# A change to a kernel

A Trainium2 kernel in raw Bass. Each change is traced through the code before it is run; then its result is given, and at the end why.

## The inputs

From the reference program:

~~~python
D_MODEL = 1024
BATCH = 1
SEQ = 512
DEPTH = 2
GRID_W = 64
CTX_LEN = 256
EPS = 1e-6
F_GROUPS = 4
F_GROUP_DIM = D_MODEL // 16
F_WIDTH = F_GROUPS * F_GROUP_DIM
M_HEADS = 4
M_HEAD_DIM = 3 * D_MODEL // 32
M_WIDTH = M_HEADS * M_HEAD_DIM
M_CHUNK = 64
K_CONV = 5
A_HEADS = 4
A_NOPE = 64
A_ROPE = 32
A_V = 3 * D_MODEL // 32
A_WIDTH = A_HEADS * A_V
Q_LORA = D_MODEL // 4
KV_LORA = D_MODEL // 8
Q_BLOCK = 128
ROPE_THETA = 10000.0
MLP_HIDDEN = 4 * D_MODEL
IN_WIDTHS = (F_WIDTH, M_WIDTH, M_WIDTH, M_WIDTH, M_WIDTH, 4 * M_HEADS, Q_LORA, KV_LORA, A_ROPE)
IN_WIDTH = F_WIDTH + 4 * M_WIDTH + 4 * M_HEADS + Q_LORA + KV_LORA + A_ROPE
MIX_WIDTH = F_WIDTH + M_WIDTH + A_WIDTH
HEAD_DIM = 64
A_Q_HEADS = 8
A_KV_HEADS = 2
B_GROUPS = ((128, 1), (512, 4), (2048, 16))
B_HEADS = 4
N_B = len(B_GROUPS)
D_FF = 4 * D_MODEL
A_Q_W = A_Q_HEADS * HEAD_DIM
A_KV_W = A_KV_HEADS * HEAD_DIM
B_W = B_HEADS * HEAD_DIM
IN_W = sum(IN_SIZES)
_drawn_inputs = setup_inputs
def setup_inputs(seed=0):
    out = dict(first_inputs(seed))
    for name, value in second_inputs(seed + 1).items():
        if name != "x":
            out[name + "_2"] = value
    return out
def setup_inputs(seed=0):
    import zlib
    import numpy as np
    out = dict(_drawn_inputs(seed))
    spreads = {}
    factors = {'g_norm1': 8.0,
     'g_norm2': 4.667,
     'g_mlstm': 8.0,
     'g_q_norm': 8.0,
     'g_kv_norm': 8.0,
     'g_final': 3.007,
     'g_mix_2': 4.308,
     'q_norm_a_2': 8.0,
     'k_norm_a_2': 8.0,
     'q_norm_b_2': 8.0,
     'k_norm_b_2': 8.0}
    for name, (base, spread) in spreads.items():
        noise = np.random.default_rng([zlib.crc32(name.encode()), seed]).standard_normal(out[name].shape)
        drawn = base * np.exp(spread * noise) if base else spread * noise
        out[name] = __import__('jax').numpy.asarray(drawn.astype(out[name].dtype))
    for name, factor in factors.items():
        out[name] = (out[name] * factor).astype(out[name].dtype)
    return out
~~~

## The kernel

This version passes the check below. Parts that the changes do not touch are left out, as marked.

~~~python
from contextlib import ExitStack, contextmanager
import concourse.bass as bass
from concourse import mybir
P = 128
D = 1024
KC = D // P
S = 512
C = 256
T_ALL = S + C
NT = S // P
NTC = T_ALL // P
EPS = 1e-6
# ... lines 13 to 35 left out
class Tally:
# ... lines 37 to 45 left out
    def next(self, key, k=1):
        self.count[key] = self.count.get(key, 0) + k
        return self._value(key)
    def now(self, key, more=0):
        return self._value(key) + more
# ... lines 51 to 68 left out
def segments(n):
    return [(0, S)] if n == S else [(0, S), (S, n)]
def program(nc, io, per_pass):
    with ExitStack() as ctx:
        def sb(name, shape, dt=F32):
            return ctx.enter_context(nc.sbuf_tensor(name, shape, dt))
        def sem(name):
            return ctx.enter_context(nc.semaphore(name))
        x = sb("x", [P, KC, T_ALL])
        h_hi = sb("h_hi", [P, KC, T_ALL], F32R)
        h_lo = sb("h_lo", [P, KC, T_ALL], F32R)
# ... lines 80 to 86 left out
        ones = sb("ones", [P, P])
        prm = sb("prm", [P, PCOLS])
        cact = sb("cact", [P, 4, KC, 2])
        mod = sb("mod", [P, 48, 2])
        gain = sb("gain", [P, 2, KC, 2])
# ... lines 92 to 95 left out
        pp = [ctx.enter_context(nc.psum_tensor(f"pair{i}", [P, PAIR_COLS], F32)) for i in range(4)]
        H32, U32 = h_hi[:].bitcast(F32), u_hi[:].bitcast(F32)
# ... lines 98 to 100 left out
        def area(off, *shape, parts=P):
            n = 1
            for s in shape:
                n *= s
            assert off + n <= ARENA, (off, shape)
            v = arena[0:parts, off:off + n]
            if len(shape) == 2:
                v = v.rearrange("p (a b) -> p a b", b=shape[1])
            if len(shape) == 3:
                v = v.rearrange("p (a b c) -> p a b c", b=shape[1], c=shape[2])
            return v
# ... lines 112 to 114 left out
        tile_used = sem("tile_used")
        job_act = sem("job_for_act")
# ... lines 117 to 123 left out
        const_in = {n: sem(f"const_in_{n}") for n in ("start", "fourier", "mla", "gqa", "dilated", "prm")}
        mod_in = [sem(f"mod_in{i}") for i in range(MOD_FIRST)]
        mod_used = sem("mod_used")
        act_dve = sem("act_dve")
        act_pool = sem("act_pool")
        act_pe = sem("act_pe")
        dve_act = sem("dve_act")
        dve_pe = sem("dve_pe")
# ... lines 132 to 139 left out
        sq_free = sem("square_free")
        rope_done = sem("rope_done")
# ... lines 142 to 149 left out
        head_w = sem("head_weights_in")
        out_done = sem("out_done")
# ... lines 152 to 158 stand in the diff
        maxt = sem("max_transposed")
        maxt_sb = sem("max_rows_in_sbuf")
        st_ready = sem("scores_t_ready")
        st_probs = sem("probs_t_in_sbuf")
# ... lines 163 to 176 left out
        fold_first = [area(MOD_FIRST * KC * 256 + 8 * KC * 2 + i * S, 2, 256) for i in range(MOD_FIRST // 2)]
        fold_ring = [area(4 * T_ALL + i * S, 2, 256) for i in range(MOD_RING)]
# ... lines 179 to 186 stand in the diff
        f_v = area(1536, NTC, 512)
        f_c = area(8 * T_ALL, 2, NT, S)
# ... lines 189 to 241 left out
        g_sq = [area(GR0 + i * S, S) for i in range(2)]
        g_qg = [area(GR0 + (2 + i) * S, S) for i in range(2)]
        g_r = [area(GR0 + (4 + i) * S, S) for i in range(2)]
# ... lines 245 to 271 left out
        def head_units(n_q, q, k, v, scale, dv, chunks_ctx, p, pt, y):
            out = []
            for i in range(n_q):
                ctx_q = i >= NT
                keys = [(S, T_ALL)] if ctx_q else [(0, S), (S, T_ALL)]
# ... lines 277 to 289 left out
        def bank(b):
            return pp[b // 2][:, (b % 2) * S:(b % 2 + 1) * S]
# ... lines 292 to 360 left out
            with t.loop(n_tiles // 2, "tiles") as i:
# ... lines 362 to 370 left out
        def _(pe):
            t = Tally(pe, "pe", per_pass)
            pe.sem_inc(tile_used, 2)
            pe.sem_inc(mod_used, MOD_FIRST)
            pe.sem_inc(pv_done, 2)
            pe.sem_inc(st_used, 3)
            pe.sem_inc(dl_used, 3)
            def barrier():
                pe.drain().then_inc(phase, 1)
                pe.wait_ge(phase, t.next(phase, 4))
                pe.sem_inc(phase_seen, 1)
            def take_pair(p):
                pe.wait_ge(pair_free[p], t.next(pair_free[p]))
            def pair_read(p):
                pe.wait_ge(pair_free[p], t.now(pair_free[p], 1))
            def tile():
                slot = t.tile % 2
                t.tile += 1
                pe.wait_ge(w_lo_done, t.next("w_pe") + 2)
                return w_hi[slot], w_lo[slot]
            def passes(w, r):
                return ((w[0], r[0]), (w[0], r[1]), (w[1], r[0]))
            def feature_job(w, kc, rows, c0, m, width, rhs, n, p, signal, k_wait=None):
                take_pair(p)
                for k in range(kc):
                    if k_wait:
                        k_wait(k)
                    for i, (a, b) in enumerate(passes(w, rhs)):
                        for lo, hi in segments(n):
                            mm = pe.matmul(pp[p][0:m, lo:hi], a[0:rows, k * width + c0:k * width + c0 + m],
# ... lines 401 to 411 stand in the diff
                for at, tok in toks:
                    for k in range(KC):
                        for i, (a, b) in enumerate(passes(H, w)):
                            mm = pe.matmul(pp[p][:, at:at + m], a[:, k, tok], b[:, k * width + c0:k * width + c0 + m],
                                           start=(k == 0 and i == 0), stop=(k == KC - 1 and i == 2))
                mm.then_inc(signal, 1)
            def mod_column(tiles, i, at):
                return pp[3][:, bass.ds(i * (4 * tiles) + (S + at), 2)]
            def folded_products(tiles, i, s, sums, vectors):
# ... lines 421 to 425 left out
            def first_mod():
                pe.wait_ge(dve_pe, t.next(dve_pe))
                pe.sem_inc(phase_seen, 1)
                with t.loop(MODT // MOD_FIRST, "mod") as i:
                    for s in range(MOD_FIRST):
                        if s % 2:
                            pe.wait_ge(dve_pe, t.next(dve_pe))
                            folded_products(MOD_FIRST, i, s, fold_first[s // 2], 2)
                            continue
# ... lines 435 to 438 left out
                                               cact[:, 0, k, :], start=(k == 0), stop=(k == KC - 1))
                        mm.then_inc(mod_used, 1)
# ... lines 441 to 447 stand in the diff
                j = 0
                for _ in range(tiles):
                    w = tile()
                    if j == 0:
                        pair_read(0)
                        pair_read(1)
                    for c in range(per_tile):
                        feature_job(w, kc, rows, c * P, P, c_wide, U, n, j % 2,
                                    tile_used if c == per_tile - 1 else job_dve)
                        j += 1
# ... lines 458 to 466 stand in the diff
                        first = (lambda k: pe.wait_ge(hid_lo, t.next(hid_lo) + 2)) if half == 0 and c == 0 else None
                        feature_job(w, 4, P, c * P, P, 512, U, n, c % 2, tile_used if c == 3 else job_dve, first)
# ... lines 469 to 472 left out
            def mlp(n, layer):
                mlp_group(n, layer, 0, True)
                with t.loop(HID // GRP - 2, f"mlp{layer}") as i:
                    mlp_group(n, layer, i + 1, False)
# ... lines 477 to 485 stand in the diff
                nt = n // P
                for i in range(nt):
                    tok = slice(i * P, (i + 1) * P)
                    plain_job(i % 2, [(pp[i % 2][:, c * 256:(c + 1) * 256], f_pf[:, c, tok], f_b, True, True)
                                      for c in range(2)], job_dve)
                pair_read(0)
                pair_read(1)
# ... lines 493 to 501 left out
            def mlstm(n):
# ... lines 503 to 512 left out
                pe.wait_ge(dve_pe, t.next(dve_pe))
                for p, src in ((0, gi), (1, ga)):
# ... lines 515 to 517 left out
                    mm.then_inc(job_dve if p == 0 else job_act, 1)
# ... lines 519 to 523 left out
                def turn_output():
                    pe.wait_ge(dve_pe, t.next(dve_pe))
# ... lines 526 to 530 left out
                for h in range(MH):
                    for d in range(2):
                        pe.wait_ge(dve_pe, t.next(dve_pe))
# ... lines 534 to 541 left out
                    pe.wait_ge(dve_pe, t.next(dve_pe, 2))
# ... lines 543 to 604 left out
            def mla(n):
# ... lines 606 to 620 left out
                for h in range(MH):
# ... lines 622 to 633 left out
                    mm.then_inc(job_act, 1)
                    pair_read(0)
                    pair_read(1)
                    pe.wait_ge(dve_pe, t.next(dve_pe))
                    attend(head_units(n // P, a_qt, a_kt, a_vh, 96 ** -0.5, AV, True, a_p, a_pt, a_y))
                pe.wait_ge(yt_free, t.now(yt_free, 1))
                out_proj(MH, 96, n, 2, 4, 512)
            def bank_product(w, c0, width, slot, signal, k_wait=None):
                take_pair(slot)
                for k in range(KC):
                    if k_wait:
                        k_wait(k)
                    for i, (a, b) in enumerate(passes(w, H)):
                        mm = pe.matmul(bank(slot), a[:, k * width + c0:k * width + c0 + P], b[:, k, 0:S],
                                       start=(k == 0 and i == 0), stop=(k == KC - 1 and i == 2))
                mm.then_inc(signal, 1)
            def bank_rope(slot, sq, qg):
                pair_read(slot)
                take_pair(2)
                pe.matmul(bank(2), b_blk, sq, start=True, stop=True).then_inc(job_act, 1)
                take_pair(3)
                pe.matmul(bank(3), b_perm, qg, start=True, stop=True).then_inc(job_dve, 1)
            def gqa():
                for p in range(4):
                    pair_read(p)
                def values(w, i, slot, signal):
                    take_pair(slot)
                    for a in range(2):
                        for k in range(KC):
                            for n, (x_, w_) in enumerate(passes(H, w)):
                                mm = pe.matmul(bank(slot)[:, a * P:(a + 1) * P], x_[:, k, (2 * i + a) * P:(2 * i + a + 1) * P],
                                               w_[:, k * 256 + P:(k + 1) * 256],
                                               start=(k == 0 and n == 0), stop=(k == KC - 1 and n == 2))
                    mm.then_inc(signal, 1)
                def maxima(j):
                    pe.wait_ge(rope_done, t.next(rope_done) + 2)
                    halves = gqa_halves(j)
                    for i in range(NT):
                        pe.wait_ge(max_done, t.next(max_done))
                        for n in range(len(halves[0][0])):
                            for kv in range(2):
                                q, k = halves[kv][0][n]
                                mm = pe.matmul(bank(4 + 2 * (i % 2) + kv), q[:, i * P:(i + 1) * P], k,
                                               start=(n == 0), stop=(n == len(halves[0][0]) - 1))
                        mm.then_inc(max_scores, 1)
                def scores(s):
# ... lines 680 to 688 left out
                    for kv in range(2):
                        nm, sel = halves[kv][1]
                        mm = pe.matmul(bank(2 * (s % 2) + kv), sel, nm, start=False, stop=True)
                    mm.then_inc(st_ready, 1)
                def outputs(s):
# ... lines 694 to 696 left out
                        pe.wait_ge(st_free, t.next(st_free))
                    for kv in range(2):
# ... lines 699 to 721 stand in the diff
                for s in range(4 * NT + 1):
                    if s < 4 * NT:
# ... lines 724 to 726 left out
                pe.wait_ge(st_free, t.now(st_free, 2))
            def dilated():
                barrier()
                pe.wait_ge(const_in["dilated"], t.next("dilated", 32))
# ... lines 731 to 752 left out
                def maxima(n, b):
                    if n != 1:
                        pe.wait_ge(rope_done, t.next(rope_done, 2) + 2)
                    take_unit(b)
                    scores(n, b, False).then_inc(dl_scores, 1)
# ... lines 758 to 789 left out
                def values(w, g, i):
                    take_pair(i)
                    for a in range(2):
                        tok = slice((2 * i + a) * P, (2 * i + a + 1) * P) if g == 0 else slice(2 * i + a, S, NT)
                        for k in range(KC):
                            for n, (x_, w_) in enumerate(passes(H, w)):
                                mm = pe.matmul(bank(i)[:, a * 256:(a + 1) * 256], x_[:, k, tok],
                                               w_[:, k * 256:(k + 1) * 256],
                                               start=(k == 0 and n == 0), stop=(k == KC - 1 and n == 2))
                    mm.then_inc(tile_used if i else job_act, 1)
# ... lines 800 to 889 left out
        def _(act):
            t = Tally(act, "act", per_pass)
            for p in range(4):
                act.sem_inc(pair_free[p], 1)
            act.sem_inc(st_probs, 2)
            def barrier():
                act.drain().then_inc(phase, 1)
                act.wait_ge(phase, t.next(phase, 4))
                act.sem_inc(phase_seen, 1)
            def finish(ins, *signals):
                ins.then_inc(own_act, 1)
                act.wait_ge(own_act, t.next(own_act))
                for s in signals:
                    act.sem_inc(s, 1)
            def split():
                slot = t.tile % 2
                t.tile += 1
                act.wait_ge(raw_in[slot], t.next(raw_in[slot], 16))
                act.wait_ge(tile_used, t.next("split"))
                act.activation(w_hi[slot][:], raw[slot][:], ACT.Copy).then_inc(w_hi_done, 1)
            def job(last=False):
                if last:
                    act.wait_ge(tile_used, t.now("split", 1))
                else:
                    act.wait_ge(job_act, t.next(job_act))
            def rsqrt_mean(out, psum, width, p, to=act_dve):
                finish(act.activation(out, psum, ACT.Ln, bias=eps[0:out.shape[0], 0:1], scale=1.0 / width),
                       *([pair_free[p]] if p is not None else []))
                act.activation(out, out, ACT.Exp, scale=-0.5).then_inc(to, 1)
# ... lines 919 to 923 left out
            def first_mod():
                act.dma_start(prm[:], io["prm"][0]).then_inc(const_in["prm"], 16)
                act.wait_ge(const_in["start"], 48)
                act.activation(cexp, cvec, ACT.Exp, scale=-1.0).then_inc(act_dve, 1)
                with t.loop(MODT // MOD_FIRST, "mod") as i:
# ... lines 929 to 931 left out
                            act.wait_ge(mod_used, used)
                            load_mod(0, mod_first, i, s)
# ... lines 934 to 940 stand in the diff
                        square(j, n)
                barrier()
                if early:
                    early()
                job()
                if which is None:
# ... lines 947 to 961 stand in the diff
                    act.wait_ge(mod_folded, t.next(mod_folded))
                    load_mod(layer + 1, mod_ring, i, s)
                def group(i, last):
# ... lines 965 to 967 left out
                    for half in range(2):
                        split()
                        if half:
                            load(0)
                        for c in range(2):
# ... lines 973 to 975 left out
                            act.activation(u_hi[:, 2 * half + c, 0:n], m_r[c][:, 0:n], ACT.Square).then_inc(hid_hi, 1)
# ... lines 977 to 982 left out
                if layer < 3:
                    act.dma_start(prm[:], io["prm"][layer + 1]).then_inc(const_in["prm"], 16)
# ... lines 985 to 990 left out
            def fourier_constants():
                act.dma_start(arena[:, 8 * T_ALL:8 * T_ALL + F_CONST], io["fconst"]).then_inc(const_in["fourier"], 16)
            def fourier(n):
# ... lines 994 to 997 left out
                for c in range(2):
                    job()
                    act.activation(u_hi[:, c, 0:n], pp[c][:, 0:n], ACT.Copy).then_inc(act_dve, 1)
                split()
            def mlstm(n):
# ... lines 1003 to 1014 left out
                act.activation(ga, ga, ACT.Ln, bias=ones[0:36, 0:1]).then_inc(act_dve, 1)
# ... lines 1016 to 1024 left out
                act.activation(emc.rearrange("p a b -> p (a b)"), pp[1][:, 0:NTC * 36], ACT.Exp).then_inc(pair_free[1], 1)
# ... lines 1026 to 1041 left out
                for h in range(MH):
# ... lines 1043 to 1060 left out
                    for j in range(NTC):
# ... lines 1062 to 1066 left out
                        for d in range(2):
                            row = 32 * d + h
                            for src, lo, hi in decay_parts(j, d, ctx_q):
                                ins = act.activation(dec[d][j % 2][:, lo:hi], src[:, lo:hi], ACT.Exp,
                                                     bias=ac[:, j, row:row + 1])
# ... lines 1072 to 1076 left out
            def attend(units, dest):
                m = len(units)
                for k in steps(units):
                    if 0 <= k - 4 < m and units[k - 4]["end"]:
                        job()
                        psum, hi, _, _ = dest(k - 4)
                        act.activation(hi, psum, ACT.Copy).then_inc(act_dve, 1)
                    if k < m:
# ... lines 1085 to 1087 left out
                        act.activation(u["p"][:, u["lo"]:u["hi"]], src[:, u["lo"]:u["hi"]], ACT.Exp,
                                       bias=nbc[:, k % 8:k % 8 + 1], scale=u["scale"],
# ... lines 1090 to 1095 left out
            def mla(n, layer):
                barrier()
                act.dma_start(arena[0:96, 5376:6400], io["mrope"]).then_inc(const_in["mla"], 16)
                act.dma_start(a_hw, io["headw"][layer * MH]).then_inc(head_w, 16)
                split()
                for c in range(2):
                    job(last=c == 1)
                    finish(act.activation(a_cq[:, c, 0:n], pp[c][:, 0:n], ACT.Copy), pair_free[c])
                    act.activation(a_sq[:, c, 0:n], a_cq[:, c, 0:n], ACT.Square).then_inc(act_dve, 1)
# ... lines 1105 to 1109 left out
                act.activation(a_sq[:, 0, :], a_ckv, ACT.Square).then_inc(pair_free[1], 1)
# ... lines 1111 to 1127 left out
            def rope_scaled(slot, col, qg, sq):
                act.wait_ge(rope_done, t.next(rope_done))
                act.activation(qg, bank(slot), ACT.Copy, scale=prm[:, col:col + 1]).then_inc(act_pool, 1)
                act.activation(sq, bank(slot), ACT.Square).then_inc(pair_free[slot], 1)
            def rope_root(out):
                job()
                rsqrt_mean(out, bank(2), 64, 2)
            def gqa():
                act.dma_start(arena[:, 0:B0], io["brope"][0]).then_inc(const_in["gqa"], 16)
                act.activation(g_sel, ident[:], ACT.Copy)
                def scaled(i, slot, last):
                    job(last=last)
                    rope_scaled(slot, PKA if i == 0 else PQA, g_qg[i % 2], g_sq[i % 2])
                def values(i, slot, last):
                    job(last=last)
                    src = bank(slot)[:, 0:2 * P].rearrange("p (a b) -> p a b", b=P)
                    act.activation(g_va[0][:, 2 * i:2 * i + 2, 0:64], src[:, :, 0:64], ACT.Copy)
                    act.activation(g_va[1][:, 2 * i:2 * i + 2, 64:128], src[:, :, 64:128], ACT.Copy)\
# ... lines 1146 to 1163 stand in the diff
                def sums(j):
                    act.wait_ge(st_used, t.now("st_base") + 4 * (j + 1) + 3)
                    act.activation(g_sum[0:64, :], bank(4 + 2 * (j % 2))[64:128, :], ACT.Copy)
                    act.activation(g_sum[64:128, :], bank(5 + 2 * (j % 2))[0:64, :], ACT.Copy).then_inc(act_dve, 1)
                def high(j):
                    act.wait_ge(dve_act, t.next(dve_act))
                    act.activation(u6_hi[:, j, :], g_y[j % 2], ACT.Copy).then_inc(act_dve, 1)
# ... lines 1171 to 1182 left out
            def dilated():
                barrier()
                act.dma_start(arena[:, 0:B0], io["brope"][1]).then_inc(const_in["dilated"], 16)
                act.dma_start(d_mask, io["mask"]).then_inc(const_in["dilated"], 16)
# ... lines 1187 to 1191 left out
                def values(g, i):
                    job(last=i == 1)
                    for a in range(2):
                        src = bank(i)[:, a * 256:(a + 1) * 256].rearrange("p (r h d) -> p r h d", r=2, h=2)
                        ins = act.activation(d_v[:, 4 * g + 2 * i + a, :, :].rearrange("p r (h d) -> p r h d", h=3)[:, :, 0:3:2, :],
                                             src, ACT.Copy)
                    ins.then_inc(pair_free[i], 1)
                def shifts():
                    act.wait_ge(dve_act, t.next(dve_act))
                    act.activation(d_nat[64:66, :], d_nat[0:2, :], ACT.Copy)
                    act.activation(d_res[64:66], d_res[0:2], ACT.Copy).then_inc(dl_shift, 1)
                def probs(pr, n, b):
# ... lines 1204 to 1206 left out
                    finish(act.activation(d_p[(4 * pr + n) % 3][:, :, 0:k], dil_unit(b)[:, :, 0:k], ACT.Exp,
                                          scale=64 ** -0.5),
                           dl_probs, *((pair_free[2], pair_free[3]) if b else (dl_unit_free,)))
                def sums():
                    act.wait_ge(dl_used, t.next(dl_used, 4) + 3)
                    act.activation(d_sum[0:64], halves(bank(6)[64:128, :]), ACT.Copy)
                    act.activation(d_sum[64:128], halves(bank(7)[0:64, :]), ACT.Copy).then_inc(act_dve, 1)
                def high(pr):
                    act.activation(halves(u6_hi[:, 4 + pr, :]), d_y[pr], ACT.Copy).then_inc(act_dve, 1)
# ... lines 1216 to 1271 left out
            act.dma_start(cvec.rearrange("p a b c -> p (a b c)"), io["cv"]).then_inc(const_in["start"], 16)
# ... lines 1273 to 1294 left out
        def _(dve):
            t = Tally(dve, "dve", per_pass)
            dve.sem_inc(w_lo_done, 2)
            dve.sem_inc(sq_free, 2)
            dve.sem_inc(decay_free, 2)
            dve.sem_inc(num_free, 1)
            dve.sem_inc(yt_free, 1)
            dve.sem_inc(rope_done, 2)
            dve.sem_inc(max_done, 2)
            dve.sem_inc(st_free, 2)
            dve.sem_inc(dl_unit_free, 1)
            dve.sem_inc(dl_out_free, 1)
            dve.sem_inc(mod_folded, MOD_RING)
            def barrier():
                dve.drain().then_inc(phase, 1)
                dve.wait_ge(phase, t.next(phase, 4))
                dve.sem_inc(phase_seen, 1)
            def finish(ins, *signals):
                ins.then_inc(own_dve, 1)
                dve.wait_ge(own_dve, t.next(own_dve))
                for s in signals:
                    dve.sem_inc(s, 1)
            def split():
                slot = t.tile % 2
                t.tile += 1
                t.next("split")
                dve.wait_ge(w_hi_done, t.next(w_hi_done))
                dve.tensor_tensor(w_lo[slot][:], raw[slot][:], w_hi[slot][:].bitcast(F32), ALU.subtract)\
                   .then_inc(w_lo_done, 1)
            def job(last=False):
                if last:
                    dve.wait_ge(tile_used, t.now("split", 1))
                else:
                    dve.wait_ge(job_dve, t.next(job_dve))
            def heard(k=1):
                dve.wait_ge(act_dve, t.next(act_dve, k))
            def residual(j, n, p, which, squares=False):
                for s, (a, b) in enumerate(segments(n)):
                    ins = dve.scalar_tensor_tensor(x[:, j, a:b], pp[p][:, a:b], mod[:, 16 + 24 * which + j, s:s + 1],
                                                   x[:, j, a:b], ALU.mult, ALU.add)
# ... lines 1335 to 1338 left out
                if j:
                    add_square(j - 1, n)
# ... lines 1341 to 1352 stand in the diff
                    split()
                    for c in range(per_tile):
# ... lines 1355 to 1357 left out
            def fold(layer, s, w, sums, vectors, signal):
                dve.wait_ge(mod_in[s], t.next(mod_in[s], 16))
                dve.sem_inc(phase_seen, 1)
# ... lines 1361 to 1379 left out
            def set_mod(tiles):
                dve.wait_ge(const_in["prm"], t.next("prm", 16))
                dve.wait_ge(mod_used, t.next(mod_used, tiles) + MOD_FIRST)
# ... lines 1383 to 1387 left out
            def norm(n, which=None, fresh=False):
                if fresh:
                    for j in range(KC):
                        if which == 0 and t.count.get("first", 0) == 0:
                            dve.sem_inc(x_done, 1)
# ... lines 1393 to 1395 left out
                heard()
                if which is None:
                    for j in range(KC):
                        finish(dve.scalar_tensor_tensor(x[:, j, 0:n], x[:, j, 0:n], gfin[:, j:j + 1], n_r[:, 0:n],
# ... lines 1400 to 1419 stand in the diff
                        dve.wait_ge(mod_used, t.next(mod_used) + MOD_FIRST - MOD_RING)
                        fold(layer + 1, s, mod_ring[s], fold_ring[s], 2 if layer == 0 else 1, mod_folded)
                def group(last):
                    for half in range(2):
                        split()
                        for c in range(2):
                            if 2 * half + c < MOD_RING:
                                ring_fold(2 * half + c)
                            dve.wait_ge(hid_hi, t.next(hid_hi))
                            dve.wait_ge(hid_full, t.next(hid_full) + 2)
                            dve.tensor_tensor(u_lo[:, 2 * half + c, 0:n], m_f[c][:, 0:n], U32[:, 2 * half + c, 0:n],
                                              ALU.subtract).then_inc(hid_lo, 1)
# ... lines 1432 to 1452 left out
            def mlstm(n):
# ... lines 1454 to 1478 left out
                ins.then_inc(dve_pe, 1)
# ... lines 1480 to 1563 left out
            def attend(units, dest):
                m = len(units)
                for k in steps(units):
                    if 0 <= k - 4 < m and units[k - 4]["end"]:
                        heard()
                        psum, _, hi32, lo = dest(k - 4)
                        dve.tensor_tensor(lo, psum, hi32, ALU.subtract).then_inc(yt_free, 1)
# ... lines 1571 to 1580 left out
                        dve.tensor_scalar(nbc[:, c:c + 1], mxc[:, c:c + 1], -u["scale"], None, ALU.mult)\
                           .then_inc(bias_done, 1)
                    if 0 <= k - 2 < m:
# ... lines 1584 to 1587 left out
                        dve.tensor_scalar(u["y"][:, u["y_col"]:u["y_col"] + u["dv"]], pp[3][:, 0:u["dv"]],
                                          rrc[:, c:c + 1], None, ALU.mult).then_inc(y_done, 1)
            def mla(n):
# ... lines 1591 to 1593 left out
                dve.tensor_tensor(a_acc[:, 0:n], a_sq[:, 0, 0:n], a_sq[:, 1, 0:n], ALU.add).then_inc(dve_pe, 1)
# ... lines 1595 to 1604 left out
                dve.wait_ge(const_in["mla"], t.next("mla", 16))
                dve.tensor_copy(a_kt[R, S:T_ALL], pp[1][R, S:T_ALL])
                dve.tensor_tensor(a_t1[R, :], pp[1][R, 0:S], a_cos[R, :], ALU.mult).then_inc(pair_free[1], 1)
                job(last=True)
                finish(dve.tensor_tensor(a_t2[R, :], pp[0][R, 0:S], a_sin[R, :], ALU.mult), pair_free[0])
                dve.tensor_tensor(a_kt[R, 0:S], a_t1[R, :], a_t2[R, :], ALU.add).then_inc(dve_pe, 1)
                for h in range(MH):
# ... lines 1612 to 1614 left out
                    dve.tensor_tensor(a_t1, pp[0][0:96, 0:S], a_cos, ALU.mult).then_inc(pair_free[0], 1)
                    job()
                    finish(dve.tensor_tensor(a_t2, pp[1][0:96, 0:S], a_sin, ALU.mult), pair_free[1])
                    dve.tensor_tensor(a_qt[:, 0:S], a_t1, a_t2, ALU.add).then_inc(dve_pe, 1)
                    attend(head_units(n // P, a_qt, a_kt, a_vh, 96 ** -0.5, AV, True, a_p, a_pt, a_y), mla_dest(h, n))
                out_proj(n, 2, 4, squares=True)
            def bank_rope(tm, qc, root, hi, lo, source, back):
                job()
                finish(dve.tensor_tensor(tm, bank(3), b_sin, ALU.mult), pair_free[3])
                dve.wait_ge(pool_dve, t.next(pool_dve))
                finish(dve.tensor_tensor(tm, tm, qc, ALU.add))
                heard()
                finish(dve.tensor_tensor(tm, tm, root, ALU.mult))
                finish(dve.tensor_copy(hi, source))
                finish(dve.tensor_tensor(lo, source, back, ALU.subtract), rope_done)
            def gqa():
                def rope(i):
                    hi, lo = (g_kh, g_kl) if i == 0 else (g_qh[:, i - 1, :], g_ql[:, i - 1, :])
                    bank_rope(g_tm, g_qc[i % 2], g_r[i % 2], hi, lo, g_tm, hi.bitcast(F32))
                def maxima(j):
                    for i in range(NT):
                        dve.wait_ge(max_scores, t.next(max_scores))
                        src = pp[2 + i % 2][:].rearrange("p (a b) -> p a b", b=S)
                        dve.tensor_reduce(g_mx[:, i, 2 * j:2 * j + 2], src, AX.X, ALU.max).then_inc(max_done, 1)
# ... lines 1639 to 1651 stand in the diff
                    finish(dve.reciprocal(g_sum, g_sum))
                    y = g_y[j % 2]
                    dve.tensor_tensor(y[0:64, :], bank(4 + 2 * (j % 2))[0:64, :], g_sum[0:64, :], ALU.mult)
                    finish(dve.tensor_tensor(y[64:128, :], bank(5 + 2 * (j % 2))[64:128, :], g_sum[64:128, :], ALU.mult),
                           st_free, dve_act)
                    heard()
                    dve.tensor_tensor(u6_lo[:, j, :], y, U632[:, j, :], ALU.subtract)
            def dilated():
                barrier()
                def rope(i):
                    g, a = i // 2, i % 2
                    hi, back, lo = (dil_part(t6, th, g, a) for t6, th in ((u6_hi, h_hi), (U632, H32), (u6_lo, h_lo)))
                    source = r_tm
                    if g:
                        source = r_tm.rearrange("p (u a b) -> p a b u", a=2, b=2)
                        hi, back, lo = (v.rearrange("p a (b u) -> p a b u", b=2) for v in (hi, back, lo))
                    bank_rope(r_tm, r_qc[i % 2], r_r[i % 2], hi, lo, source, back)
# ... lines 1669 to 1673 left out
                def maxima(n, b):
                    finish(masked(n, b))
                    if n < 2:
                        for at, width, c, _ in dil_blocks(n):
                            ins = dve.tensor_reduce(d_mx[0][:, c, :], dil_unit(b)[:, :, at:at + width], AX.X, ALU.max)
                    else:
                        ins = dve.tensor_reduce(d_mx[n - 1].rearrange("p c h -> p h c"), dil_scores(b, n), AX.X, ALU.max)
                    finish(ins, *freed(b))
# ... lines 1682 to 1694 left out
                def scaled(pr):
                    heard()
                    finish(dve.reciprocal(d_sum, d_sum))
                    dve.tensor_tensor(d_y[pr][0:64], halves(bank(6)[0:64, :]), d_sum[0:64], ALU.mult)
                    finish(dve.tensor_tensor(d_y[pr][64:128], halves(bank(7)[64:128, :]), d_sum[64:128], ALU.mult),
                           dl_out_free, *([dve_act] if pr else []))
                def low(pr):
                    heard()
                    dve.tensor_tensor(halves(u6_lo[:, 4 + pr, :]), d_y[pr], halves(U632[:, 4 + pr, :]), ALU.subtract)
# ... lines 1704 to 1761 left out
            dve.wait_ge(const_in["start"], 48)
# ... lines 1763 to 1784 left out
        def _(pool):
            t = Tally(pool, "pool", per_pass)
            pool.sem_inc(hid_full, 2)
            pool.sem_inc(hid_lo, 2)
            def barrier():
                pool.drain().then_inc(phase, 1)
                pool.wait_ge(phase, t.next(phase, 4))
# ... lines 1792 to 1803 stand in the diff
                        pool.wait_ge(hid_hi, t.next(hid_hi))
                        pool.wait_ge(hid_lo, t.next(hid_lo))
                        pool.tensor_tensor(m_f[i % 2][:, 0:n], m_r[i % 2][:, 0:n], m_r[i % 2][:, 0:n], ALU.mult)\
# ... lines 1807 to 1811 left out
            def mlstm(n):
# ... lines 1813 to 1821 left out
                for h in range(MH):
                    pool.wait_ge(act_pool, t.next(act_pool))
# ... lines 1824 to 1835 left out
            def rope_cos(count, qg, qc):
                for i in range(count):
                    pool.wait_ge(act_pool, t.next(act_pool))
                    pool.wait_ge(rope_done, t.next(rope_done))
                    pool.tensor_tensor(qc[i % 2], qg[i % 2], b_cos, ALU.mult).then_inc(pool_dve, 1)
            pool.memset(ones[:], 1.0)
# ... lines 1842 to 1848 left out
                norm(n)
                mlp(n, layer)
# ... lines 1851 to 1859 stand in the diff
                pool.memset(d_v[:, :, :, 64:128], 1.0)
                rope_cos(12, r_qg, r_qc)
# ... lines 1862 to 1867 left out
def _w_tile(w, cols=None, rows=P):
    import numpy as np
    k = w.shape[0] // rows
    t = np.zeros((P, TILE), w.dtype)
    t[:rows, :k * w.shape[1]] = w.reshape(k, rows, -1).transpose(1, 0, 2).reshape(rows, -1)
    return t
# ... lines 1874 to 1881 left out
def _weights(a):
    import numpy as np
    tiles = []
    fw, mw = 256, MH * MD
    for l in range(2):
# ... lines 1887 to 1907 left out
        tiles.append(_w_tile(w[:, cq0:cq0 + 256]))
        tiles.append(_w_tile(w[:, ckv0:ckv0 + 128]))
# ... lines 1910 to 1912 left out
        tiles.append(_w_tile(kr))
        oa = o[fw + mw:]
        for c in range(2):
            tiles.append(_w_tile(oa[:, c * 512:(c + 1) * 512], rows=AV))
# ... lines 1917 to 1925 stand in the diff
                tiles.append(_w_tile(np.concatenate([w[:, b:b + 128], w[:, b + 256:b + 384]], 1)))
            for g in range(3 if pr == 0 else 0):
                b = 768 + 768 * g
                tiles.append(_w_tile(w[:, b + 512:b + 768]))
        for i in range(8):
            b = 768 * 4 + 256 * i
            tiles.append(_w_tile(w[:, b:b + 256]))
        ba = a["w_branch_a_2"][l].reshape(2, 4, 64, D).transpose(1, 0, 2, 3).reshape(512, D)
        br = np.concatenate([ba, a["w_branch_b_2"][l]], 0)
# ... lines 1935 to 1979 left out
        (np.concatenate([np.cos(v) for v in (a16[0], a16[0], a16[1], a16[1])]),
         np.concatenate([-np.sin(a16[0]), np.sin(a16[0]), -np.sin(a16[1]), np.sin(a16[1])]),
         np.arange(64).reshape(2, 2, 16)[:, ::-1].reshape(-1)),
# ... lines 1983 to 1987 left out
        for half in range(2):
# ... lines 1989 to 2044 left out
    out.update(prm=prm, cv=np.ascontiguousarray(cv.transpose(1, 0, 2, 3).reshape(P, -1)), modw=modw, headw=headw)
# ... lines 2046 to 2063 left out
~~~

## The check

Each version is built for the chip and then run in the instruction-level simulator with its race detector on. The run must end, and the outputs must be finite and agree with the reference within bounds. A version can fail by a data race, a semaphore race, a deadlock, NaN or inf, wrong values, a read of memory that it has not written, or a refusal by the build. The simulator fills memory that was never written with NaN and refuses most reads of bytes that still belong to an earlier tile.

## Change 1, to the kernel above

~~~diff
--- before.py
+++ after.py
@@ -152,7 +152,7 @@
         x_in = sem("x_in")
         x_done = sem("x_chunk_final")
         h_ready = sem("h_chunk_ready")
-        t_even = sem("x_scaled_even")
+        last_sq = sem("last_square")
         mod_folded = sem("mod_folded")
         max_scores = sem("max_scores_ready")
         max_done = sem("max_reduced")
@@ -179,8 +179,7 @@
         n_sq = [area(i * T_ALL, T_ALL) for i in range(2)]
         n_acc = area(2 * T_ALL, T_ALL)
         n_r = area(3 * T_ALL, T_ALL)
-        n_t = [area((4 + i) * T_ALL, T_ALL) for i in range(2)]
-        n_f = [area((6 + i) * T_ALL, T_ALL) for i in range(2)]
+        n_t = [area((4 + i) * T_ALL, T_ALL) for i in range(4)]
         m_r = [area((8 + i) * T_ALL, T_ALL) for i in range(2)]
         m_f = [area((10 + i) * T_ALL, T_ALL) for i in range(2)]
         f_pf = area(0, 2, T_ALL)
@@ -401,11 +400,22 @@
                                            b[0:rows, k, lo:hi], start=(k == 0 and i == 0),
                                            stop=(k == kc - 1 and i == 2))
                 mm.then_inc(signal, 1)
+            def first_jobs(w, outs, n, signals):
+                for k in range(KC):
+                    h_wait(k)
+                    for c, out in enumerate(outs):
+                        for i, (a, b) in enumerate(passes(w, H)):
+                            for lo, hi in segments(n):
+                                mm = pe.matmul(out[:, lo:hi], a[:, k * 256 + c * P:k * 256 + (c + 1) * P], b[:, k, lo:hi],
+                                               start=(k == 0 and i == 0), stop=(k == KC - 1 and i == 2))
+                        if k == KC - 1:
+                            mm.then_inc(signals[c], 1)
             def plain_job(p, parts, signal):
                 take_pair(p)
                 for out, a, b, first, last in parts:
                     mm = pe.matmul(out, a, b, start=first, stop=last)
-                mm.then_inc(signal, 1)
+                if signal is not None:
+                    mm.then_inc(signal, 1)
             U, H = (u_hi, u_lo), (h_hi, h_lo)
             def token_job(w, c0, m, width, toks, p, signal):
                 take_pair(p)
@@ -441,7 +451,11 @@
             def norm(n):
                 barrier()
                 pe.wait_ge(dve_pe, t.next(dve_pe))
-                plain_job(0, [(pp[0][:, a:b], ones[:], n_acc[:, a:b], True, True) for a, b in segments(n)], job_act)
+                plain_job(0, [(pp[0][:, a:b], ones[:], n_acc[:, a:b], True, False) for a, b in segments(n)], None)
+                pe.wait_ge(last_sq, t.next(last_sq))
+                for a, b in segments(n):
+                    mm = pe.matmul(pp[0][:, a:b], ones[:], n_sq[1][:, a:b], start=False, stop=True)
+                mm.then_inc(job_act, 1)
             def h_wait(k):
                 pe.wait_ge(h_ready, t.next(h_ready))
             def out_proj(kc, rows, n, tiles, per_tile, c_wide):
@@ -458,9 +472,13 @@
             def mlp_group(n, layer, i, first_group):
                 for half in range(2):
                     w = tile()
+                    if first_group and half == 0:
+                        take_pair(0)
+                        take_pair(1)
+                        first_jobs(w, (pp[0], pp[1]), n, (job_act, tile_used))
+                        continue
                     for c in range(2):
-                        feature_job(w, KC, P, c * P, P, 256, H, n, c, tile_used if c else job_act,
-                                    h_wait if first_group and half == c == 0 else None)
+                        feature_job(w, KC, P, c * P, P, 256, H, n, c, tile_used if c else job_act)
                 for half in range(2):
                     w = tile()
                     for c in range(4):
@@ -477,9 +495,9 @@
                 mlp_group(n, layer, HID // GRP - 1, False)
             def fourier(n):
                 w = tile()
-                for c in range(2):
-                    feature_job(w, KC, P, c * P, P, 256, H, n, c, tile_used if c else job_act,
-                                None if c else h_wait)
+                take_pair(0)
+                take_pair(1)
+                first_jobs(w, (pp[0], pp[1]), n, (job_act, tile_used))
                 pair_read(0)
                 pair_read(1)
                 pe.wait_ge(const_in["fourier"], t.next("fourier", 16))
@@ -699,23 +717,30 @@
                         mm = pe.matmul(bank(4 + 2 * (j % 2) + kv), g_va[kv][:, c, :], g_p[s % 3][:, kv, :],
                                        start=(c == 0), stop=(c == NT - 1))
                     mm.then_inc(st_used, 1)
-                w = tile()
-                bank_product(w, 0, 256, 0, job_act, h_wait)
-                values(w, 0, 1, job_act)
+                take_pair(0)
+                take_pair(1)
+                first_jobs(tile(), (bank(0), bank(1)), S, (job_act, tile_used))
                 pe.wait_ge(const_in["gqa"], t.next("gqa", 16))
                 bank_rope(0, g_sq[0], g_qg[0])
+                w = tile()
+                bank_product(w, 0, 256, 0, job_act)
+                bank_rope(1, g_sq[1], g_qg[1])
+                bank_product(w, P, 256, 1, tile_used)
+                bank_rope(0, g_sq[0], g_qg[0])
+                t.next(rope_done)
+                maxima(0)
+                w = tile()
+                bank_product(w, 0, 256, 0, job_act)
+                bank_rope(1, g_sq[1], g_qg[1])
+                maxima(1)
+                values(w, 0, 1, job_act)
+                bank_rope(0, g_sq[0], g_qg[0])
                 values(w, 1, 0, tile_used)
-                bank_product(tile(), 0, P, 1, tile_used)
-                bank_product(tile(), 0, P, 0, tile_used)
-                t.next(rope_done)
-                for j in range(4):
-                    bank_rope(1 - j % 2, g_sq[(j + 1) % 2], g_qg[(j + 1) % 2])
-                    if j + 2 < 4:
-                        bank_product(tile(), 0, P, 1 - j % 2, tile_used)
-                    if j:
-                        maxima(j - 1)
+                maxima(2)
                 maxima(3)
                 pe.wait_ge(max_done, t.now(max_done, 2))
+                for p in range(4):
+                    pair_read(p)
                 for i in range(NT):
                     mm = pe.transpose(bank(2)[0:8, i * P:(i + 1) * P], g_mx[:, i, :], ident[:])
                 mm.then_inc(maxt, 1)
@@ -934,7 +959,7 @@
             def square(j, n):
                 act.wait_ge(x_done, t.next(x_done))
                 act.wait_ge(sq_free, t.next(sq_free))
-                act.activation(n_sq[j % 2][:, 0:n], x[:, j, 0:n], ACT.Square).then_inc(act_dve, 1)
+                act.activation(n_sq[j % 2][:, 0:n], x[:, j, 0:n], ACT.Square).then_inc(act_dve if j < KC - 1 else last_sq, 1)
             def norm(n, which=None, fresh=False, early=None):
                 if fresh:
                     for j in range(KC):
@@ -947,15 +972,12 @@
                     rsqrt_mean(n_r[:, 0:n], pp[0][:, 0:n], D, 0)
                     return
                 finish(act.activation(n_r[:, 0:n], pp[0][:, 0:n], ACT.Ln, bias=eps[:, 0:1], scale=1.0 / D), pair_free[0])
-                finish(act.activation(n_r[:, 0:n], n_r[:, 0:n], ACT.Exp, scale=-0.5), act_dve, act_pool)
+                act.activation(n_r[:, 0:n], n_r[:, 0:n], ACT.Exp, scale=-0.5).then_inc(act_dve, 1)
                 for j in range(KC):
-                    if j % 2:
-                        act.wait_ge(dve_act, t.next(dve_act))
-                    else:
-                        act.wait_ge(t_even, t.next(t_even))
+                    act.wait_ge(dve_act, t.next(dve_act))
                     for s, (a, b) in enumerate(segments(n)):
-                        ins = act.activation(h_hi[:, j, a:b], n_t[j % 2][:, a:b], ACT.Identity,
-                                             bias=mod[:, 24 * which + j, s:s + 1], scale=gain[:, which, j, s:s + 1])
+                        ins = act.activation(h_hi[:, j, a:b], n_t[j % 4][:, a:b], ACT.Identity,
+                                             bias=mod[:, 24 * which + j, s:s + 1])
                     ins.then_inc(act_dve, 1)
             def mlp(n, layer):
                 def load_ring(i, s):
@@ -1146,18 +1168,19 @@
                        .then_inc(pair_free[slot], 1)
                 split()
                 scaled(0, 0, False)
+                scaled(1, 1, True)
+                rope_root(g_r[0])
+                split()
+                scaled(2, 0, False)
+                rope_root(g_r[1])
+                scaled(3, 1, True)
+                rope_root(g_r[0])
+                split()
+                scaled(4, 0, False)
+                rope_root(g_r[1])
                 values(0, 1, False)
                 rope_root(g_r[0])
                 values(1, 0, True)
-                split()
-                scaled(1, 1, True)
-                split()
-                scaled(2, 0, True)
-                for j in range(4):
-                    rope_root(g_r[(j + 1) % 2])
-                    if j + 2 < 4:
-                        split()
-                        scaled(j + 3, 1 - j % 2, True)
                 act.wait_ge(maxt, t.next(maxt))
                 act.activation(g_nm[0:8, :], bank(2)[0:8, :], ACT.Copy, scale=-1.0)
                 act.activation(g_nm[64:72, :], bank(2)[0:8, :], ACT.Copy, scale=-1.0).then_inc(maxt_sb, 1)
@@ -1341,12 +1364,15 @@
                 if j == KC - 1:
                     add_square(j, n)
             def add_square(j, n):
+                if j == KC - 1:
+                    dve.sem_inc(sq_free, 1)
+                    return
                 heard()
                 if j == 0:
                     ins = dve.tensor_copy(n_acc[:, 0:n], n_sq[0][:, 0:n])
                 else:
                     ins = dve.tensor_tensor(n_acc[:, 0:n], n_acc[:, 0:n], n_sq[j % 2][:, 0:n], ALU.add)
-                finish(ins, sq_free, *([dve_pe] if j == KC - 1 else []))
+                finish(ins, sq_free, *([dve_pe] if j == KC - 2 else []))
             def out_proj(n, tiles, per_tile, squares=False):
                 j = 0
                 for _ in range(tiles):
@@ -1400,20 +1426,26 @@
                                                         ALU.mult, ALU.mult), x_done)
                     return
                 def scaled(j):
-                    finish(dve.tensor_tensor(n_t[j % 2][:, 0:n], x[:, j, 0:n], n_r[:, 0:n], ALU.mult), dve_act)
+                    if j >= 4:
+                        dve.wait_ge(h_ready, t.now(h_ready) - (KC - j + 3))
+                    for s, (a, b) in enumerate(segments(n)):
+                        ins = dve.scalar_tensor_tensor(n_t[j % 4][:, a:b], x[:, j, a:b], gain[:, which, j, s:s + 1],
+                                                       n_r[:, a:b], ALU.mult, ALU.mult)
+                    ins.then_inc(dve_act, 1)
+                def low(j):
+                    heard()
+                    for s, (a, b) in enumerate(segments(n)):
+                        ins = dve.scalar_tensor_tensor(h_lo[:, j, a:b], n_t[j % 4][:, a:b],
+                                                       mod[:, 24 * which + j, s:s + 1], H32[:, j, a:b],
+                                                       ALU.add, ALU.subtract)
+                    ins.then_inc(h_ready, 1)
+                t.next(h_ready, KC)
+                scaled(0)
                 scaled(1)
                 for j in range(KC):
-                    if j % 2 == 0:
-                        dve.wait_ge(t_even, t.next(t_even))
-                        if j:
-                            scaled(j + 1)
-                    for s, (a, b) in enumerate(segments(n)):
-                        ins = dve.tensor_scalar(n_f[j % 2][:, a:b], n_t[j % 2][:, a:b], gain[:, which, j, s:s + 1],
-                                                mod[:, 24 * which + j, s:s + 1], ALU.mult, ALU.add)
-                    finish(ins)
-                    heard()
-                    dve.tensor_tensor(h_lo[:, j, 0:n], n_f[j % 2][:, 0:n], H32[:, j, 0:n], ALU.subtract)\
-                       .then_inc(h_ready, 1)
+                    low(j)
+                    if j + 2 < KC:
+                        scaled(j + 2)
             def mlp(n, layer):
                 def ring_fold(s):
                     if layer < 3:
@@ -1639,13 +1671,14 @@
                 split()
                 rope(0)
                 split()
+                rope(1)
+                rope(2)
                 split()
-                for j in range(4):
-                    rope(j + 1)
-                    if j + 2 < 4:
-                        split()
-                    if j:
-                        maxima(j - 1)
+                maxima(0)
+                rope(3)
+                maxima(1)
+                rope(4)
+                maxima(2)
                 maxima(3)
                 for j in range(4):
                     heard()
@@ -1792,12 +1825,6 @@
                 pool.sem_inc(phase_seen, 1)
             def norm(n):
                 barrier()
-                pool.wait_ge(act_pool, t.next(act_pool))
-                for j in range(0, KC, 2):
-                    if j:
-                        pool.wait_ge(h_ready, t.next(h_ready, 2) - 1)
-                    pool.tensor_tensor(n_t[0][:, 0:n], x[:, j, 0:n], n_r[:, 0:n], ALU.mult).then_inc(t_even, 1)
-                t.next(h_ready, 2)
             def mlp(n, layer):
                 def group():
                     for i in range(4):
@@ -1851,9 +1878,9 @@
             barrier()
             for layer in range(2, 4):
                 norm(S)
+                pool.wait_ge(const_in["gqa"], t.next("gqa", 16))
                 pool.memset(g_va[0][:, :, 64:128], 1.0)
                 pool.memset(g_va[1][:, :, 0:64], 1.0)
-                pool.wait_ge(const_in["gqa"], t.next("gqa", 16))
                 rope_cos(5, g_qg, g_qc)
                 barrier()
                 pool.wait_ge(const_in["dilated"], t.next("dilated", 32))
@@ -1917,9 +1944,10 @@
         tiles += _mlp_tiles(a["w_up"][l], a["w_down"][l])
     for l in range(2):
         w = a["w_in_2"][l]
-        tiles.append(_w_tile(w[:, 512:768]))
-        for j in range(4):
-            tiles.append(_w_tile(np.concatenate([w[:, 64 * b:64 * b + 64] for b in (j, j + 4)], 1)))
+        heads = [np.concatenate([w[:, 64 * b:64 * b + 64] for b in (j, j + 4)], 1) for j in range(4)]
+        keys, values = w[:, 512:640], w[:, 640:768]
+        for pair in ((keys, heads[0]), (heads[1], heads[2]), (heads[3], values)):
+            tiles.append(_w_tile(np.concatenate(pair, 1)))
         for pr in range(2):
             for g in range(3):
                 b = 768 + 768 * g + 128 * pr
~~~

### Trace

1. Hunks, in order.
- Semaphore `t_even` becomes `last_sq`.
- `n_f` goes; `n_t` has four slots at arena columns 3072..6144.
- PE gains `first_jobs`; `plain_job` accepts no signal.
- PE `norm` adds a second accumulating matmul from `n_sq[1]`.
- `mlp_group` and `fourier` use `first_jobs` on pp[0], pp[1].
- PE `gqa` is reordered over three weight tiles, banks 0..3.
- ACT `square(7)` signals `last_sq`; ACT `norm` drops `act_pool` and `gain`.
- ACT `gqa` is reordered.
- DVE `add_square` skips j=7; DVE `norm` has `scaled`/`low`.
- DVE `gqa` is reordered.
- Pool `norm` is only a barrier; its gqa const wait moves up.
- Layers 2-3 pack three tiles instead of five.

2. Squares. ACT `square(j)` waits `sq_free` for its (j+1)th count, with 2 seeded. `square(7)` needs 8, so adds 0..5 are finished, and add 5 was the last reader of `n_sq[1]`. DVE now hears seven `act_dve` increments, and ACT gives seven plus one `last_sq`. `dve_pe` moves to j=6, when `n_acc` is complete over 0..6. The bare `dve.sem_inc(sq_free, 1)` follows the `finish` of add 6, so the total stays eight.

3. Can the bare increment let the next norm overwrite `n_sq[1]` while PE reads it? `square(1)` of the next norm runs on ACT after ACT's `job()`, which waits for the `job_act` increment on the last of those matmuls. That line orders the overwrite.

4. PE norm sum. The first matmul of each segment has start=True, stop=False, and the second start=False, stop=True. For n=768 the segments 0..512 and 512..768 lie in different 2 KiB banks, so the Trainium skill's PSUM page, on a first matmul clearing bits over its bank, gives no clash. `last_sq` rises before ACT's barrier drain, so that wait cannot hang.

5. `first_jobs`. Per k one `h_wait`, eight in all, matching eight `h_ready` increments from `low`. The outputs interleave but own distinct banks: pp[0]/pp[1], or bank(0)/bank(1). At k=7 the c=0 product signals `job_act`, then c=1 signals `tile_used`, as the replaced calls in `mlp_group` and `fourier` did. Both pairs are taken first; pair 0 was freed by the norm's Ln, and pair 1 by earlier jobs that do not depend on this product.

6. DVE `norm`. Issue order is scaled 0, 1, low 0, scaled 2, low 1, scaled 3, low 2, scaled 4, ..., low 5, scaled 7, low 6, low 7. After `t.next(h_ready, KC)`, `scaled(4)` waits base+8-7 = base+1, so low 0 is complete; low 0 itself heard ACT's read of slot 0. `scaled(7)` waits base+4, so low 3 is complete. Each wait is met by earlier instructions on the same queue. `dve_act` is raised eight times and waited eight times.

7. Is a same-engine read of `n_t` in `low` unordered? The Trainium skill's VectorE page says the drain does not make this safe. Here ACT waits `dve_act` from `scaled(j)`, and `low(j)` hears ACT's `h_hi` increment, so a semaphore chain lies between. The `n_r` Exp signals `act_dve`, consumed by the `heard()` before. The arithmetic is (x·gain·r)+shift on both sides, with `h_lo` the residue of `h_hi`. All inputs are fp32 in SBUF with [P,1] pointer scalars, legal for DVE.

8. Removed pool waits. The old pool waited `act_pool` and `h_ready`. Could its `g_va` memset now hit norm buffers? It first waits `const_in["gqa"]`, whose DMA ACT issues after its eight `dve_act` waits, hence after PE's reads of `n_acc` and `n_sq[1]`. The last lows, 6 and 7, read columns 4608..6144, exactly where old lows 6 and 7 read `n_f`, which the old memset was not ordered with either. Old late accesses to n_t and n_r were likewise unordered with it, and that version passed the race detector, so those columns are clear. `g_sel`'s columns are not printed, but after ACT's last wait only lows 6 and 7 remain of DVE's norm, at the same addresses as before. The pool lines for mlstm are left out.

9. `gqa` on PE, with job_act numbers: keys (1, bank 0), head 0 (tile_used, bank 1), rope 0 (2), head 1 (3, bank 0), rope 1 (4), head 2 (tile_used, bank 1), rope 2 (5), maxima 0, head 3 (6, bank 0), rope 3 (7), maxima 1, values 0 (8, bank 1), rope 4 (9), values 1 (tile_used, bank 0), maxima 2, 3.
ACT waits: scaled 0 (1), scaled 1 (tile), root (2), split, scaled 2 (3), root (4), scaled 3 (tile), root (5), split, scaled 4 (6), root (7), values 0 (8), root (9), values 1 (tile). These match one for one.

10. Deadlock question: do the DVE splits block PE? DVE runs split, rope 0, split, rope 1, rope 2, split, maxima 0, rope 3, maxima 1, rope 4, maxima 2, 3. PE's maxima 0 stalls at i=2 until DVE's maxima 0; before it DVE needs rope 2 (PE already issued it) and ACT's third split, which follows root (5), also issued. PE's rope 3 needs bank 3 freed by rope 2. PE's rope 4 needs rope 3, which precedes DVE maxima 1. No cycle.

11. Reuse. `scaled(2)` waits rope_done 3 = 2 seeded + rope 0, so `g_qg[0]`, `g_sq[0]`, `g_r[0]` are free. `scaled(3)` waits 4 and `scaled(4)` waits 5. PE's extra `t.next` makes maxima 0 wait 4 (ropes 0, 1), then 5, 6, 7: each head is ready. Takes and frees: bank 0 four and four, bank 1 three and three, banks 2 and 3 five and five.

12. The added `pair_read` loop makes PE wait for both values copies and for bank(2) before transposes and scores; `g_va` is then filled, with pool's ones ordered through `pool_dve` and rope.

13. Weights. The third tile is heads[3] then values; `values` reads columns `k * 256 + P:(k + 1) * 256`, the values half. Heads use c0=0 or P with width 256. PE, ACT and DVE each consume three tiles, and 5 to 3 keeps slot parity. The definition of `n_tiles` is left out.

14. `job(last=True)` compares `tile_used` with the split count plus one while two are seeded; the lines that reconcile this are left out. Each new use follows its own split with no other split between, as in the old `values(1, 0, True)`, so the relation is unchanged.

15. No fault follows from the printed lines. The riskiest new access is the rewrite of the four-slot `n_t` under `low`, closed by `dve.wait_ge(h_ready, t.now(h_ready) - (KC - j + 3))`. The forecast is a pass, with hidden arena offsets as the residual doubt.

Verdict before the run: it passes the check (chance of passing: 86 in 100).

### Result

The version passed the check. It also gave the right result on a Trainium2 chip.

## Why change 1 passed

A near version failed with a data race:

~~~text
PsumBankConflict: PSUM bank conflict (core 0): PE WRITE(pair0) and the earlier Activation READ(pair0) both use PSUM bank 0, partitions 0-31, and nothing orders them: the earlier instruction is Activation instruction #901 and engine PE is only synchronized with Activation instructions through #899.
Prior Instruction I-15697 : ACT Activation out=[dt.float32@arena_set+2112:[[15360, 128], [128, 2], [1, 64]]] in=[dt.float32@pair0_set+64:[[1024, 128], [128, 2], [1, 64]], 0, 1, 0] func=ActivationFunctionType.Copy  update:S[pair_free0]++1
[cut]
~~~

From that version to this one:

~~~diff
--- before.py
+++ after.py
@@ -740,4 +740,6 @@
                 maxima(3)
                 pe.wait_ge(max_done, t.now(max_done, 2))
+                for p in range(4):
+                    pair_read(p)
                 for i in range(NT):
                     mm = pe.transpose(bank(2)[0:8, i * P:(i + 1) * P], g_mx[:, i, :], ident[:])
~~~

The place most easily broken is the end of `gqa` on PE. The reorder makes `values(w, 1, 0, tile_used)` the last use of bank 0 before the scores, so ACT's copies of it into `g_va` have no later `take_pair(0)` on PE to order them. PE's `maxima(2)` and `maxima(3)` use banks 4 to 7, and `max_done` comes from DVE, which last heard ACT at rope 4, before those copies, so neither orders those copies. The scores then write `bank(2 * (s % 2) + kv)`, which for s=0, kv=0 is bank 0.

The loop `for p in range(4): pair_read(p)` keeps this right: `pair_read(0)` waits for the `pair_free[0]` increment on ACT's second copy.

Without the loop the message names that copy, #901: its input starts at `pair0_set+64`, its output is `arena_set+2112`, and it updates `S[pair_free0]++1`. PE was synchronized only through #899. The PE write is likely the first score product; the message names only `pair0`. The rule that two engines may not access one PSUM bank and quadrant unordered is in the message and in the Trainium skill's PSUM page.

In the earlier kernel `values(w, 1, 0, tile_used)` came early, and later bank products took slot 0 again, so `take_pair` ordered PE behind the copy.

The trace in hindsight. The forecast was right. Step 12 decided it: the added loop makes PE wait "for both values copies" before "transposes and scores". It did not say that scores overwrite bank 0, and step 15 ranked the `n_t` rewrite as riskier. Recounting confirms bank 0 with four takes and four frees, bank 1 with three and three, banks 2 and 3 with five and five, and `job_act` reaching nine. Step 8 leans partly on arena offsets that are left out and on the earlier pass, and step 14 on other left-out lines. The pass settles both for the simulator; the chip run gave the right result but does not itself prove the ordering.

To carry over. When a reorder moves a bank's last evacuation to the end of a phase, check that the next engine to write that bank still waits for that copy, since an earlier `take_pair` may have supplied the order only by its old position.
